# A change to a kernel

A Trainium2 kernel in raw Bass. Each change is traced through the code before it is run; then its result is given, and at the end why.

## The inputs

From the reference program:

~~~python
D_MODEL = 1024
BATCH = 1
SEQ = 256
DEPTH = 2
CHUNK = 64
N_META = 16
N_PAD = CHUNK - N_META
N_MIXERS = 2
RMS_EPS = 1e-6
L2_EPS = 1e-6
GDN_QK_HEADS = 8
GDN_V_HEADS = 16
GDN_HEAD_DIM = 128
GDN_CONV = 4
GDN_KEY_DIM = GDN_QK_HEADS * GDN_HEAD_DIM
GDN_VAL_DIM = GDN_V_HEADS * GDN_HEAD_DIM
GDN_QKV_DIM = 2 * GDN_KEY_DIM + GDN_VAL_DIM
GDN_IN = GDN_QKV_DIM + GDN_VAL_DIM + 2 * GDN_V_HEADS
ML_HEADS = 4
ML_QK_DIM = 128
ML_V_DIM = 256
ML_GATE_CAP = 15.0
ML_QK_TOT = ML_HEADS * ML_QK_DIM
ML_V_TOT = ML_HEADS * ML_V_DIM
ML_IN = 2 * ML_QK_TOT + 2 * ML_V_TOT + 2 * ML_HEADS
FFN_DIM = 2816
FFN_CONV = 3
N_GDN_LAYERS = (DEPTH + 1) // 2
N_ML_LAYERS = DEPTH // 2
CONV_WIDTH = 512
CONV_K = 3
SWA_HEADS = 8
SWA_KV_HEADS = 2
SWA_HEAD_DIM = 64
WINDOW = 128
SWA_BLOCK = 128
GLA_HEADS = 4
GLA_DK = 64
GLA_DV = 128
GLA_GATE_RANK = 16
GLA_GATE_TAU = 16.0
GLA_CHUNK = 64
MLA_HEADS = 4
MLA_Q_RANK = 256
MLA_KV_RANK = 128
MLA_NOPE = 64
MLA_ROPE = 32
MLA_V = 128
MLA_BLOCK = 128
def setup_inputs(seed=0):
    out = dict(first_inputs(seed))
    for name, value in second_inputs(seed + 1).items():
        if name != "x":
            out[name + "_2"] = value
    return out
def setup_inputs(seed=0):
    import zlib
    import numpy as np
    out = dict(_drawn_inputs(seed))
    spreads = {}
    factors = {'ev_sinks_2': 8.0,
     'od_gla_w_gate_2': 3.784,
     'od_gla_b_gate_2': 8.0,
     'od_gla_norm_g_2': 8.0,
     'od_mla_q_norm_g_2': 8.0,
     'od_mla_kv_norm_g_2': 8.0}
    for name, (base, spread) in spreads.items():
        noise = np.random.default_rng([zlib.crc32(name.encode()), seed]).standard_normal(out[name].shape)
        drawn = base * np.exp(spread * noise) if base else spread * noise
        out[name] = __import__('jax').numpy.asarray(drawn.astype(out[name].dtype))
    for name, factor in factors.items():
        out[name] = (out[name] * factor).astype(out[name].dtype)
    return out
~~~

## The kernel

This version passes the check below. Parts that the changes do not touch are left out, as marked.

~~~python
from contextlib import ExitStack
import numpy as np
import concourse.bass as bass
from concourse import mybir
from concourse.alu_op_type import AluOpType as ALU
F32 = mybir.dt.float32
F32R = mybir.dt.float32r
ACT = mybir.ActivationFunctionType
AX = mybir.AxisListType.X
P = 128
D = 1024
KC = D // P
N_META, SEQ = 16, 256
T1 = N_META + SEQ
T2 = SEQ
# ... lines 16 to 18 left out
GK, GV, GD = 8, 16, 128
CHUNKS = ((0, T1 % P), (T1 % P, P), (T1 % P + P, P))
NCH, HEAD_T = len(CHUNKS), T1 % P
LEVELS = [1 << s for s in range(1, HEAD_T.bit_length() - 1)]
NF = NCH - 1
GROWS = 48
# ... lines 25 to 29 left out
FC = FF // P
# ... lines 31 to 33 left out
SLOTS = 4
AHEAD = 3
# ... lines 36 to 42 left out
    def mark(self, name):
        self.seen += 1
        base, turns = self.loop or (0, 1)
        self.table[name] = (base, self.seen, turns)
        return self.sem, 1
    def repeat(self, turns):
        return _Repeat(self, turns)
    def at(self, name, i=None):
        if not self.counted and name not in self.table:
            return self.sem, 1
        base, seen, turns = self.table[name]
        per_turn = self.table.get(("per turn", base), 0)
        if i is None:
            return self.sem, base + (turns - 1) * per_turn + seen
        return self.sem, i * per_turn + (base + seen)
class _Repeat:
    def __init__(self, steps, turns):
        self.steps, self.turns = steps, turns
# ... lines 61 to 91 left out
PHASES = [("gdn_in", "tiles", 48), ("gdn_out", "wide", 16), ("up0", "tiles", 44), ("down0", "wide", 22),
          ("ml_in", "tiles", 25), ("ml_out", "wide", 8), ("up1", "tiles", 44), ("down1", "wide", 22),
          ("ev_in", "tiles", 18), ("ev_out", "wide", 8), ("up2", "tiles", 44), ("down2", "wide", 22),
          ("od_in", "tiles", 17), ("od_out", "wide", 8), ("up3", "tiles", 44), ("down3", "wide", 22)]
FIRST_BLOCK, _n = {}, 0
for _name, _kind, _count in PHASES:
    FIRST_BLOCK[_name] = _n
    _n += _count
NBLOCKS = _n
COUNT = {n: c for n, _, c in PHASES}
# ... lines 102 to 140 left out
def lay_out(a):
# ... lines 142 to 146 left out
    def ffn(gate, up, down):
        both = np.stack([gate.reshape(D, FC, P), up.reshape(D, FC, P)], 2).reshape(D, 2 * f)
        return [tile_blocks(both), wide_blocks(down)]
# ... lines 150 to 158 stand in the diff
    u = a["ffn_w_up"]
    stream += ffn(u[0, :, :f], u[0, :, f:], a["ffn_w_down"][0])
    mlg = np.zeros((D, P), np.float32)
    mlg[:, 0:4], mlg[:, 32:36] = mw[:, 3072:3076], mw[:, 3076:3080]
    stream += [tile_blocks(np.concatenate([mlg, mw[:, :3072]], 1)), wide_blocks(a["ml_w_out"][0])]
# ... lines 164 to 176 left out
    def rows(v):
# ... lines 178 to 182 left out
    for n in range(2):
        cw = np.concatenate([a["ffn_conv_w"][n], a["ffn_conv_b"][n][None]], 0)
        both = np.stack([cw[:, :f].reshape(4, FC, P), cw[:, f:].reshape(4, FC, P)], 2).reshape(4, 2 * f)
        put(f"ffn{n}", per_tile(both))
    put("ev_conv", per_tile(a["ev_conv_w_2"][0]))
# ... lines 188 to 200 left out
    gates = np.concatenate([gw[:, 6160:], gw[:, 6144:6160], gw[:, 6160:]], 1)
# ... lines 202 to 214 left out
def build(nc, stream, params, consts, mla, hs_in, out, table):
# ... lines 216 to 230 left out
    xf, xs = shared("xf", [P, 2 * KC, T1], "xs", [P, 2 * KC, T1])
    y = sb("y", [P, KC, T1])
    sq = sb("sq", [P, KC, T1])
    rs, rsr = shared("rs", [P, 2, T1], "rsr", [P, 2, T1])
# ... lines 235 to 240 left out
    big, hf = shared("big", [P, 48, T1], "hf", [P, 48, T1])
    mix = sb("mix", [P, KC, T1])
    cv = sb("cv", [P, 8, T1])
    work = sb("work", [P, WORK])
    bank = [ctx.enter_context(nc.psum_tensor(f"bank{i}", [P, 512], F32)) for i in range(8)]
    def pv(name, k=0, n=1, rows=P):
        lo = AT[name][0] + k
        return par[0:rows, lo:lo + n]
    def cn(name, rows=P, lo=0, cols=None):
        a, b = CAT[name]
        return con[0:rows, a + lo:a + lo + cols if cols else b]
    ones, ident = cn("ones"), cn("ident")
# ... lines 253 to 257 left out
    block_split = sem("block_split")
    block_used = sem("block_used")
    bank_free = sem("bank_free")
# ... lines 261 to 263 left out
    def S(phase, engine):
        key = f"{phase}_{engine}"
        if key not in steps:
            steps[key] = Steps(sem(key), table, key)
        return steps[key]
# ... lines 269 to 282 left out
    def split_hi(act, n, i=0):
        s = n % SLOTS
        act.wait_ge(block_loaded[s], i * (16 * 8 // SLOTS) + 16 * (n // SLOTS + 1))
        if n >= SLOTS:
            act.wait_ge(block_used, i * 8 + (n - SLOTS + 1))
        nc.scalar.activation(whi[:, s, :], raw[:, s, :], ACT.Copy).then_inc(hi_split, 1)
    def split_lo(dve, n, i=0):
        s = n % SLOTS
        dve.wait_ge(hi_split, i * 8 + (n + 1))
        nc.vector.tensor_tensor(wlo[:, s, :], raw[:, s, :], whi[:, s, :].bitcast(F32), ALU.subtract).then_inc(block_split, 1)
    def fourth(phase):
        return FIRST_BLOCK[phase] + AHEAD
    def split_all(engine, split, phase, lo=0, count=None):
        b0 = FIRST_BLOCK[phase] + AHEAD + lo
        n = min(count or COUNT[phase] - lo, NBLOCKS - b0)
        if n >= 16:
            with engine.Fori(0, n // 8) as i:
                for j in range(8):
                    split(engine, b0 + j, i)
        for j in range(n // 8 * 8 if n >= 16 else 0, n):
            split(engine, b0 + j)
    def three(out_, slot, c, hi, lo, start, stop):
        w = slice(c * P, (c + 1) * P)
        nc.tensor.matmul(out_, whi[:, slot, w], hi, start=start, stop=False)
        nc.tensor.matmul(out_, whi[:, slot, w], lo, start=False, stop=False)
        return nc.tensor.matmul(out_, wlo[:, slot, w], hi, start=False, stop=stop)
    def pe_tiles(pe, phase, g0, name, count=None, meanwhile=lambda k: None):
        b0, n = FIRST_BLOCK[phase], count or COUNT[phase]
        T = width(phase)
        mm = nc.tensor.matmul
        for k in range(KC + 1):
            if k < KC:
                w = slice(k * P, (k + 1) * P)
                pe.wait_ge(*S("norm", "act").at(f"{name}_hi{k}"))
                for j in range(AHEAD):
                    o, s = rhs_out(g0 + j, phase), (b0 + j) % SLOTS
                    if k == 0:
                        pe.wait_ge(block_split, b0 + j + 1)
                        pe.wait_ge(bank_free, g0 + j + 1)
                    mm(o, whi[:, s, w], xs[:, k, 0:T], start=(k == 0), stop=False)
                    mm(o, wlo[:, s, w], xs[:, k, 0:T], start=False, stop=False)
            if k:
                meanwhile(k - 1)
                w = slice((k - 1) * P, k * P)
                pe.wait_ge(*S("norm", "dve").at(f"{name}_lo{k - 1}"))
                for j in range(AHEAD):
                    last = mm(rhs_out(g0 + j, phase), whi[:, (b0 + j) % SLOTS, w], xs[:, KC + k - 1, 0:T], start=False, stop=(k == KC))
                    if k == KC:
                        last.then_inc(block_used, 1)
        def tile(j, i=0):
            g = g0 + j
            pe.wait_ge(block_split, i * 8 + (b0 + j + 1))
            pe.wait_ge(bank_free, i * 8 + (g + 1))
            for k in range(KC):
# ... lines 337 to 345 stand in the diff
        if FIRST_BLOCK[phase] < FIRST_BLOCK["ev_in"]:
            return T1
        return TB if phase in ("up2", "od_in", "up3") else T2
    def rhs_out(g, phase):
        return bank[g % 8][:, 0:width(phase)]
    def wide_done(engine, phase, m):
        if m < 7:
            engine.wait_ge(*S("wide", "pe").at(f"{phase}_m{m}"))
        else:
            engine.wait_ge(block_used, used_after(phase))
    def pe_wide(pe, phase, g0, ready, bank_ready=lambda pe, b: None):
        b0, n = FIRST_BLOCK[phase], COUNT[phase]
        T = T1 if b0 < FIRST_BLOCK["ev_in"] else T2
        def rows(k, i=None):
            at = k if i is None else i * 8 + k
            lo = n + k if i is None else i * 8 + (n + k)
            pe.wait_ge(block_split, (0 if i is None else i * 8) + (b0 + k + 1))
            ready(pe, k, i)
            for m in range(8):
                if k == 0 and i is None:
                    pe.wait_ge(bank_free, g0 + m + 1)
                    bank_ready(pe, (g0 + m) % 8)
                last = three(rhs_out(g0 + m, phase), (b0 + k) % SLOTS, m, hf[:, at, 0:T], hf[:, lo, 0:T], k == 0, k == n - 1)
                if i is None and k == n - 1 and m < 7:
                    last.then_inc(*S("wide", "pe").mark(f"{phase}_m{m}"))
            last.then_inc(block_used, 1)
        if n == 22:
            rows(0)
            with pe.Fori(0, 2) as i:
                for k in range(1, 9):
                    rows(k, i)
            for k in range(17, 22):
                rows(k)
        else:
            for k in range(n):
                rows(k)
# ... lines 382 to 387 left out
    def act_scale(act, name, g, dst, T, count, eps):
        act.wait_ge(*S("norm", "pe").at(name))
        nc.scalar.activation(dst, bank[g % 8][:, 0:T], ACT.Ln, bias=eps, scale=1.0 / count).then_inc(bank_free, 1)
        act.wait_ge(bank_free, 8 + g + 1)
        nc.scalar.activation(dst, dst, ACT.Exp, scale=-0.5).then_inc(*S("norm", "act").mark(f"{name}_scale"))
# ... lines 393 to 414 left out
    def mix_act(act, name, src, n, ready):
        ready(act)
        for k in range(n):
            nc.scalar.activation(hf[:, k, 0:src(k).shape[1]], src(k), ACT.Copy).then_inc(*S("norm", "act").mark(f"{name}_hi{k}"))
    def mix_dve(dve, name, src, n, ready):
        ready(dve)
        for k in range(n):
            T = src(k).shape[1]
            dve.wait_ge(*S("norm", "act").at(f"{name}_hi{k}"))
            nc.vector.tensor_tensor(hf[:, n + k, 0:T], src(k), hf[:, k, 0:T].bitcast(F32), ALU.subtract
                                    ).then_inc(*S("norm", "dve").mark(f"{name}_lo{k}"))
# ... lines 426 to 428 left out
        for _ in range(n):
# ... lines 430 to 447 left out
    def post_act(act, name, g, phase):
        for m in range(KC):
# ... lines 450 to 457 stand in the diff
            dve.wait_ge(*S("norm", "act").at(f"{name}_{m}"))
            nc.vector.tensor_scalar(y[:, m, :], bank[(g - 8 + m) % 8][:, 0:T1], pv("norm_w", row * KC + m), None, ALU.mult).then_inc(bank_free, 1)
        scaled(0)
        for m in range(1, FIRST_SUM):
# ... lines 462 to 464 left out
            nc.vector.tensor_tensor(sq[:, 0, :], sq[:, 0, :], sq[:, m, :], ALU.add).then_inc(*v.mark(f"{name}_sum{m}"))
        for m in range(1, AHEAD + 2):
            scaled(m)
        split()
        for m in range(AHEAD + 2, KC):
# ... lines 470 to 475 stand in the diff
        dve.wait_ge(*v.at(f"{name}_y{m}"))
        nc.vector.tensor_tensor(hs[:, m, :], hs[:, m, :], y[:, m, :], ALU.add).then_inc(*v.mark(f"{name}_h{m}"))
    def pair_sum(dve, name, m, T):
        v = S("norm", "dve")
        dve.wait_ge(*S("norm", "act").at(f"{name}_{m}"))
        nc.vector.tensor_tensor(sq[:, m, 0:T], sq[:, m - 1, 0:T], sq[:, m, 0:T], ALU.add).then_inc(*v.mark(f"{name}_pair{m}"))
# ... lines 482 to 536 left out
        for tap in range(1, taps):
# ... lines 538 to 550 left out
    def pairs(engine, pair, steps_=None):
# ... lines 552 to 568 left out
    TAIL = 4
    w_bias = head_v[:, 0:8]
    def ffn_act(act, f, g0):
        st, v, b0, c0 = S("ffn", "act"), S("ffn", "dve"), FIRST_BLOCK[f"up{f}"], CONV0[f"up{f}"]
# ... lines 573 to 595 left out
    def ffn_dve(dve, f, g0):
        st, a_, b0 = S("ffn", "dve"), S("ffn", "act"), FIRST_BLOCK[f"up{f}"]
        T = T1 if f < 2 else T2
# ... lines 599 to 618 left out
    def ffn_pool(pool, f, g0):
        st, T = S("ffn", "pool"), T1 if f < 2 else T2
        def pair(j, i, base):
# ... lines 622 to 626 left out
            if f < 2:
                pool.wait_ge(*S("ffn", "act").at(f"silu{f}_{base}_{j}", i))
                nc.gpsimd.tensor_tensor(h, cv[:, 2 * j, 0:T], h, ALU.mult).then_inc(*st.mark(f"h{f}_{base}_{j}"))
                pool.wait_ge(*st.at(f"h{f}_{base}_{j}", i))
            else:
                pool.wait_ge(bank_free, ii * 8 + (8 + g0 + base + 2 * j + 2))
            nc.gpsimd.tensor_copy(hi, h).then_inc(*st.mark(f"hi{f}_{base}_{j}"))
            pool.wait_ge(*st.at(f"hi{f}_{base}_{j}", i))
            nc.gpsimd.tensor_tensor(lo, h, hi.bitcast(F32), ALU.subtract).then_inc(conv_taken, 2)
# ... lines 636 to 639 left out
            pe.wait_ge(conv_taken, c if i is None else i * 16 + c)
        return ready
    G, _g = {}, 0
# ... lines 643 to 649 stand in the diff
    def used_after(phase):
        return FIRST_BLOCK[phase] + COUNT[phase]
    at = lambda ap, c: ap[:, CHUNKS[c][0]:CHUNKS[c][0] + CHUNKS[c][1]]
    wk = lambda lo, n: work[:, lo:lo + n]
    flat = lambda ap: ap.rearrange("p a b -> p (a b)")
    over = lambda ap, n: ap.unsqueeze(1).to_broadcast([ap.shape[0], n, ap.shape[1]])
    alone = lambda ap, n: ap.unsqueeze(2).to_broadcast([ap.shape[0], ap.shape[1], n])
# ... lines 657 to 689 left out
    G_tok, bias, el, eG, gt = (tabs[:, NCH * GROWS + n * NCH * GV:NCH * GROWS + (n + 1) * NCH * GV] for n in range(5))
# ... lines 691 to 709 left out
    def gdn_gates_act(act):
        g, a_ = G["gdn_g"], S("gdn", "act")
        A = nc.scalar.activation
        rows = lambda name: pv(name, rows=GROWS)
# ... lines 714 to 719 left out
        A(row_t, row_t, ACT.Exp, scale=-1.0).then_inc(*a_.mark("e"))
        act.wait_ge(*a_.at("e"))
        A(row_t, row_t, ACT.Ln, bias=1.0).then_inc(*a_.mark("softplus"))
# ... lines 723 to 726 left out
        v, a_ = S("gdn", "dve"), S("gdn", "act")
# ... lines 728 to 732 left out
        pl, c0 = S("gdn", "pool"), CONV0["gdn_in"]
# ... lines 734 to 740 left out
        W = par[:, lo:lo + 128].rearrange("p (t k) -> p t k", k=4)
        return [(bank[(G["gdn_in"] + 2 * j + a) % 8], 2 * j + a, W[:, i * 8 + (2 * j + a), :]) for a in range(2)]
    def gdn_in_dve(dve):
        st_, g0, b0 = S("gin", "dve"), G["gdn_in"], FIRST_BLOCK["gdn_in"]
# ... lines 745 to 751 left out
        st_, g0, b0, c0 = S("gin", "act"), G["gdn_in"], FIRST_BLOCK["gdn_in"], CONV0["gdn_in"]
# ... lines 753 to 778 left out
        m, v, a_, pl = S("gdn", "pe"), S("gdn", "dve"), S("gdn", "act"), S("gdn", "pool")
# ... lines 780 to 1071 left out
        m, v, a_, pl = S("gdn", "pe"), S("gdn", "dve"), S("gdn", "act"), S("gdn", "pool")
        A = nc.scalar.activation
# ... lines 1074 to 1082 left out
        A(rk_row, rk_row, ACT.Exp, scale=-0.5).then_inc(*a_.mark("rk"))
# ... lines 1084 to 1247 left out
        m, v, a_, pl = S("gdn", "pe"), S("gdn", "dve"), S("gdn", "act"), S("gdn", "pool")
        tt, ts, stt = nc.vector.tensor_tensor, nc.vector.tensor_scalar, nc.vector.scalar_tensor_tensor
# ... lines 1250 to 1413 left out
        nc.vector.tensor_tensor(hf[:, 16 + k, :], big[:, 32 + k, :], hf[:, k, :].bitcast(F32), ALU.subtract).then_inc(*S("norm", "dve").mark(f"gdn_lo{k}"))
# ... lines 1415 to 1418 left out
        m, v, a_, pl = S("gdn", "pe"), S("gdn", "dve"), S("gdn", "act"), S("gdn", "pool")
        tt = nc.gpsimd.tensor_tensor
# ... lines 1421 to 1467 left out
    vt = work[:, 3640:4408].rearrange("p (b d) -> p b d", b=3)
# ... lines 1469 to 1471 left out
        A = nc.scalar.activation
# ... lines 1473 to 1478 left out
        A(i_row, i_row, ACT.Identity, bias=pv("ml_ib", rows=MH)).then_inc(*s.mark("ib"))
        A(f_row, f_row, ACT.Identity, bias=pv("ml_fb", rows=MH)).then_inc(*s.mark("fb"))
        act.wait_ge(*s.at("fb"))
        A(i_row, i_row, ACT.Tanh, scale=1.0 / GATE_CAP).then_inc(*s.mark("i"))
        A(f_row, f_row, ACT.Tanh, scale=1.0 / GATE_CAP).then_inc(*s.mark("tf"))
# ... lines 1484 to 1487 left out
        A(s_row, s_row, ACT.Exp, scale=-GATE_CAP).then_inc(*s.mark("ef"))
        act.wait_ge(*s.at("ef"))
        A(s_row, s_row, ACT.Ln, bias=1.0).then_inc(*s.mark("lf"))
# ... lines 1491 to 1503 left out
        b0, g0 = FIRST_BLOCK["ml_in"], G["ml_in"]
# ... lines 1505 to 1510 left out
        s, a_ = S("ml", "dve"), S("ml", "act")
        ts, stt, tt = nc.vector.tensor_scalar, nc.vector.scalar_tensor_tensor, nc.vector.tensor_tensor
# ... lines 1513 to 1533 left out
        mx = scan(dve, s, "m", f_row, t4_row, ALU.max, T1, lambda n: ml_tile_dve(dve, between[n]) if n in between else None)
# ... lines 1535 to 1540 left out
        g0, b0, a_ = G["ml_in"], FIRST_BLOCK["ml_in"], S("ml", "act")
# ... lines 1542 to 1549 left out
        m, v, a_, pl = S("ml", "pe"), S("ml", "dve"), S("ml", "act"), S("ml", "pool")
# ... lines 1551 to 1556 left out
        def weights(h):
            if h:
                pe.wait_ge(*v.at(f"P{h - 1}"))
                pe.wait_ge(*a_.at(f"em{h - 1}"))
            else:
                pe.wait_ge(*v.at("ctok"))
            sel = ident[0:MH, h:h + 1].to_broadcast([MH, P])
            mm(bank[0][:, 0:T1], sel, cmax_row, start=True, stop=True)
            mm(bank[1][:, 0:T1], sel, m_row, start=True, stop=True).then_inc(*m.mark(f"rows{h}"))
            for b, (lo, n) in enumerate(JB):
                last = mm(bank[2][0:n, OFF[b]:OFF[b] + T1 - lo], big[:, 4 + h, lo:lo + n], big[:, h, lo:T1], start=True, stop=True)
            last.then_inc(*m.mark(f"S{h}"))
# ... lines 1569 to 1599 left out
        m, v, a_ = S("ml", "pe"), S("ml", "dve"), S("ml", "act")
        A = nc.scalar.activation
        def weights(h):
            act.wait_ge(*m.at(f"rows{h}"))
            if h > 1:
                act.wait_ge(*v.at(f"den{h - 2}"))
            A(em[h % 2], bank[1][:, 0:T1], ACT.Exp, scale=-1.0).then_inc(*a_.mark(f"em{h}"))
            act.wait_ge(*v.at(f"Z{h}"))
            A(zbuf[:, 0:416], zbuf[:, 0:416], ACT.Exp, scale=-1.0).then_inc(*a_.mark(f"Ea{h}"))
            A(zbuf[0:16, 416:432], zbuf[0:16, 416:432], ACT.Exp, scale=-1.0).then_inc(*a_.mark(f"E{h}"))
# ... lines 1610 to 1638 left out
        m, v, a_ = S("ml", "pe"), S("ml", "dve"), S("ml", "act")
        ts, stt, tt = nc.vector.tensor_scalar, nc.vector.scalar_tensor_tensor, nc.vector.tensor_tensor
# ... lines 1641 to 1644 left out
        def weights(h):
            dve.wait_ge(*m.at(f"rows{h}"))
            if h:
                dve.wait_ge(*v.at(f"P{h - 1}"))
            for b, (lo, n) in enumerate(JB):
                ts(zbuf[0:n, OFF[b]:OFF[b] + T1 - lo], bank[0][0:n, lo:T1], work[0:n, 2180 + 4 * b + h:2181 + 4 * b + h], 0.0,
                   ALU.subtract, ALU.max).then_inc(*v.mark(f"Z{h}" if b == 2 else f"Z{h}{b}"))
            dve.wait_ge(*m.at(f"S{h}"))
            dve.wait_ge(*a_.at(f"E{h}"))
            if h > 1:
                dve.wait_ge(*m.at(f"n{h - 2}2"))
            tt(pbuf[h % 2][:, 0:416], zbuf[:, 0:416], bank[2][:, 0:416], ALU.mult).then_inc(*v.mark(f"Pa{h}"))
            tt(pbuf[h % 2][0:16, 416:432], zbuf[0:16, 416:432], bank[2][0:16, 416:432], ALU.mult).then_inc(*v.mark(f"P{h}"))
# ... lines 1658 to 1677 left out
        v, pl = S("ml", "dve"), S("ml", "pool")
# ... lines 1679 to 1683 left out
    X = lambda k: hs[:, k, N_META:T1]
# ... lines 1685 to 1696 left out
        name, g, a_ = f"ln{n}", G[f"lm{n}"], S("norm", "act")
# ... lines 1698 to 1710 left out
    def ln_dve(dve, n, which, layer, phase, wide, split):
        name, g = f"ln{n}", G[f"lm{n}"]
        st, a_ = S("norm", "dve"), S("norm", "act")
        stt = nc.vector.scalar_tensor_tensor
# ... lines 1715 to 1752 left out
    def residual_dve(dve, n, which, layer):
        st = S("norm", "dve")
        dve.wait_ge(*S("norm", "act").at(f"ln{n}v_scale"))
        for m in range(KC):
            nc.vector.scalar_tensor_tensor(yt(m), yt(m), pv(which, 2 * layer * KC + m), rs[:, 0, 0:T2], ALU.mult, ALU.mult
                                           ).then_inc(*st.mark(f"ln{n}_g{m}"))
    def residual_act(act, n, which, layer):
        for m in range(KC):
# ... lines 1761 to 1772 stand in the diff
        for t, (fn, scale) in enumerate(OD_KINDS):
            bk, wb = bank[(g0 + t) % 8], w_bias[:, t % 8:t % 8 + 1]
            split_hi(act, b0 + t + TAIL)
            act.wait_ge(*v.at(f"u{t}"))
            nc.scalar.activation(wb, bk[:, T2:T2 + 1], ACT.Copy, scale=scale).then_inc(*a_.mark(f"wb{t}"))
            act.wait_ge(*a_.at(f"wb{t}"))
            nc.scalar.activation(big[:, t, 0:T2], bk[:, 0:T2], fn, scale=scale, bias=wb).then_inc(bank_free, 1)
    def od_in_dve(dve):
        g0, b0, v = G["od_in"], FIRST_BLOCK["od_in"], S("od", "dve")
        dve.wait_ge(*S("norm", "act").at("ln1v_scale"))
        for t in range(COUNT["od_in"]):
            u = bank[(g0 + t) % 8][:, 0:T2]
            dve.wait_ge(block_used, b0 + t + 1)
            nc.vector.tensor_tensor(u, u, rs[:, 0, 0:T2], ALU.mult).then_inc(*v.mark(f"u{t}"))
# ... lines 1787 to 1797 left out
    vswa = spare[:, 1024:1280].rearrange("p (b d) -> p b d", b=2)
# ... lines 1799 to 1801 left out
    def attn_pe(pe, ph, units, vtok, meanwhile=lambda n: None):
        m, v, a_ = S(ph, "pe"), S(ph, "dve"), S(ph, "act")
        mm = nc.tensor.matmul
        U = len(units)
        for n in range(QB):
            W = 128 * (n + 1)
            per = 512 // W
# ... lines 1809 to 1833 left out
    def attn_act(act, ph, U, sink, slot, meanwhile=lambda n: None):
        m, v, a_ = S(ph, "pe"), S(ph, "dve"), S(ph, "act")
        A = nc.scalar.activation
        for n in range(QB):
            W = 128 * (n + 1)
            for us in halves(U):
                act.wait_ge(*v.at(f"e{n}_{us[0]}"))
                if sink:
                    es = st8(2)[:, us[0]:us[-1] + 1]
                    A(es, es, ACT.Exp).then_inc(*a_.mark(f"es{n}_{us[0]}"))
                for u in us:
                    p = probs[:, u * W:(u + 1) * W]
                    A(p, p, ACT.Exp, bias=st8(1)[:, u:u + 1]).then_inc(*a_.mark(f"e{n}_{u}"))
            meanwhile(2 * n)
            order = sorted(range((n + 1) * U // 4), key=lambda t: t * 4 % U)
            for t in order:
                act.wait_ge(*m.at(f"t{n}_{t}"))
                A(ptr[:, t * 512:(t + 1) * 512], bank[t][:, :], ACT.Copy).then_inc(*a_.mark(f"t{n}_{t}"))
            meanwhile(2 * n + 1)
            act.wait_ge(*m.at(f"o{n}"))
            A(mix[:, slot:slot + 4, n * 128:(n + 1) * 128], bank[7][:, :].rearrange("p (t i) -> p t i", t=4), ACT.Copy
              ).then_inc(*a_.mark(f"out{n}"))
    def attn_dve(dve, ph, U, scale, mask, sink, meanwhile=lambda n: None):
        m, v, a_ = S(ph, "pe"), S(ph, "dve"), S(ph, "act")
        ts, stt, tt = nc.vector.tensor_scalar, nc.vector.scalar_tensor_tensor, nc.vector.tensor_tensor
        for n in range(QB):
            W = 128 * (n + 1)
            per = 512 // W
            pr = probs[:, 0:U * W].rearrange("p (u w) -> p u w", u=U)
            mk = (mask if n else mask[:, 128:256]).unsqueeze(1).to_broadcast([P, per, W])
# ... lines 1864 to 1868 left out
            for us in halves(U):
                w = slice(us[0], us[-1] + 1)
                mx, ng, es = (st8(k)[:, w] for k in range(3))
                nc.vector.reduce_max(mx, pr[:, w, :], axis=AX).then_inc(*v.mark(f"mx{n}_{us[0]}"))
                dve.wait_ge(*v.at(f"mx{n}_{us[0]}"))
                if sink:
                    tt(mx, mx, pv("sinks", 0, 8)[:, w], ALU.max).then_inc(*v.mark(f"ms{n}_{us[0]}"))
                    dve.wait_ge(*v.at(f"ms{n}_{us[0]}"))
                    tt(es, pv("sinks", 0, 8)[:, w], mx, ALU.subtract).then_inc(*v.mark(f"es{n}_{us[0]}"))
                ts(ng, mx, -1.0, None, ALU.mult).then_inc(*v.mark(f"e{n}_{us[0]}"))
            meanwhile(2 * n)
            for us in halves(U):
                w = slice(us[0], us[-1] + 1)
                es, sm, rc = (st8(k)[:, w] for k in range(2, 5))
                dve.wait_ge(*a_.at(f"e{n}_{us[-1]}"))
                nc.vector.reduce_sum(sm, pr[:, w, :], axis=AX).then_inc(*v.mark(f"sm{n}_{us[0]}"))
                dve.wait_ge(*v.at(f"sm{n}_{us[0]}"))
                if sink:
                    tt(sm, sm, es, ALU.add).then_inc(*v.mark(f"sd{n}_{us[0]}"))
                    dve.wait_ge(*v.at(f"sd{n}_{us[0]}"))
                nc.vector.reciprocal(rc, sm).then_inc(*v.mark(f"r{n}_{us[0]}"))
# ... lines 1890 to 1934 stand in the diff
    LA, LB, RR = (xf[:, 2 * s:2 * s + 2, 0:T2] for s in range(3))
    LB_SUM = LA if (T2 - 1).bit_length() % 2 == 0 else LB
# ... lines 1937 to 1945 left out
    def gla_scores_pe(pe, parts):
        mm = nc.tensor.matmul
        for part in parts:
# ... lines 1949 to 1951 left out
            for h in range(4):
                t, a = divmod(h, 2)
                rows = slice(64 * a, 64 * a + 64)
# ... lines 1955 to 1968 left out
        A, v, a_ = nc.scalar.activation, S("gla", "dve"), S("gla", "act")
# ... lines 1970 to 1980 left out
        v, tt = S("gla", "dve"), nc.vector.tensor_tensor
# ... lines 1982 to 2003 left out
        m, v, a_ = S("gla", "pe"), S("gla", "dve"), S("gla", "act")
# ... lines 2005 to 2012 left out
        last = mm(bank[4][:, 0:T2], ones, csq[2], start=True, stop=True)
# ... lines 2014 to 2030 left out
        m, a_ = S("gla", "pe"), S("gla", "act")
        A = nc.scalar.activation
# ... lines 2033 to 2042 left out
        A(LB, LB, ACT.Exp, scale=-1.0).then_inc(*a_.mark("e"))
        act.wait_ge(*a_.at("e"))
        A(LB, LB, ACT.Ln, bias=1.0).then_inc(*a_.mark("ln"))
# ... lines 2046 to 2060 left out
        m, v, a_, pl = S("gla", "pe"), S("gla", "dve"), S("gla", "act"), S("gla", "pool")
        ts, stt, tt = nc.vector.tensor_scalar, nc.vector.scalar_tensor_tensor, nc.vector.tensor_tensor
# ... lines 2063 to 2092 left out
        a_, pl = S("gla", "act"), S("gla", "pool")
# ... lines 2094 to 2115 left out
        m, v, a_ = S("mla", "pe"), S("mla", "dve"), S("mla", "act")
# ... lines 2117 to 2141 left out
        m, a_ = S("mla", "pe"), S("mla", "act")
        A = nc.scalar.activation
# ... lines 2144 to 2150 left out
        m, a_ = S("mla", "pe"), S("mla", "act")
# ... lines 2152 to 2159 left out
    def mla_norm_dve(dve):
        v, a_ = S("mla", "dve"), S("mla", "act")
        stt, tt = nc.vector.scalar_tensor_tensor, nc.vector.tensor_tensor
# ... lines 2163 to 2172 left out
    def mla_dve(dve):
# ... lines 2174 to 2176 left out
        for h in range(4):
# ... lines 2178 to 2183 left out
            tt(qrot[h], qrot[h], tmp96, ALU.add).then_inc(*v.mark(f"q{h}"))
# ... lines 2185 to 2192 left out
    eps_1 = con_eps[:, 0:1]
    eps_o = con_eps[:, 1:2]
    eps_ln = con_eps[:, 2:3]
    block = ctx.enter_context(nc.Block())
# ... lines 2197 to 2205 stand in the diff
    mix1 = lambda k: mix[:, k, :]
    mix2 = lambda k: mix[:, k, 0:T2]
    @block.sync
# ... lines 2209 to 2212 left out
    def _(pool):
        nc.gpsimd.memset(con_eps[:, 2:3], LN_EPS).then_inc(*S("init", "pool").mark("epsln"))
        nc.gpsimd.memset(con_eps[:, 0:1], RMS_EPS).then_inc(*S("init", "pool").mark("eps"))
        nc.gpsimd.memset(con_eps[:, 1:2], RMS_EPS * GD * L2_EPS).then_inc(*S("init", "pool").mark("epsq"))
        gdn_squares_pool(pool)
        gdn_pool(pool)
# ... lines 2219 to 2225 stand in the diff
    @block.scalar
    def _(act):
# ... lines 2228 to 2230 left out
        pre_act(act, "pre0", G["pre0"], lambda act, m: None, lambda: [split_hi(act, n) for n in range(AHEAD)])
# ... lines 2232 to 2251 left out
        mix_act(act, "ml", mix1, 8, lambda e: e.wait_ge(*S("ml", "dve").at("o31")))
# ... lines 2253 to 2258 left out
        split_all(act, split_hi, "down1", 1, COUNT["down1"] - 2)
        nc.scalar.preload_act_table_set(LN_EXP)
        post_act(act, "post3", G["post3"], "down1")
        last_act(act, "post3", "b2")
# ... lines 2263 to 2269 stand in the diff
        nc.scalar.preload_act_table_set(SILU)
        ffn_act(act, 2, G["up2"])
        residual_act(act, 0, "ln_mix", 0)
        split_all(act, split_hi, "down2", 1)
        nc.scalar.preload_act_table_set(LN_EXP)
        ln_act(act, 1, "ln_ffn", 0, 'od_in')
        act.wait_ge(block_used, used_after("down2"))
# ... lines 2277 to 2294 left out
    def _(dve):
# ... lines 2296 to 2314 left out
        mix_dve(dve, "ml", mix1, 8, lambda e: e.wait_ge(*S("ml", "dve").at("o31")))
        split_all(dve, split_lo, "ml_out", 1, COUNT["ml_out"] - 2)
        post_dve(dve, "post2", G["post2"], 5, lambda: split_lo(dve, used_after("ml_out") + AHEAD - 1))
        next_dve(dve, "post2", "pre3", 6, "up1")
        ffn_dve(dve, 1, G["up1"])
# ... lines 2320 to 2328 stand in the diff
        residual_dve(dve, 0, "ln_mix", 0)
        split_all(dve, split_lo, "down2", 1, COUNT["down2"] - 2)
        ln_dve(dve, 1, "ln_ffn", 0, 'od_in', "down2", lambda: split_lo(dve, used_after("down2") + AHEAD - 1))
# ... lines 2332 to 2342 left out
    def _(pe):
# ... lines 2344 to 2355 left out
        pe_tiles(pe, "ml_in", G["ml_in"], "pre2", None, in_wave("pre2"))
        ml_pe(pe)
        pe_wide(pe, "ml_out", G["ml_out"], mix_ready("ml"))
        post_pe(pe, "post2", G["post2"])
# ... lines 2360 to 2368 stand in the diff
        ln_pe(pe, 1)
        pe_tiles(pe, "od_in", G["od_in"], "ln1", None, ln_wave(1))
        odd_pe(pe)
        pe_wide(pe, "od_out", G["od_out"], mix_ready("od"))
# ... lines 2373 to 2393 left out
~~~

## The check

Each version is built for the chip and then run in the instruction-level simulator with its race detector on. The run must end, and the outputs must be finite and agree with the reference within bounds. A version can fail by a data race, a semaphore race, a deadlock, NaN or inf, wrong values, a read of memory that it has not written, or a refusal by the build. The simulator fills memory that was never written with NaN and refuses most reads of bytes that still belong to an earlier tile.

## Change 1, to the kernel above

~~~diff
--- before.py
+++ after.py
@@ -150,9 +150,11 @@
     ev, od = a["ev_w_in_2"][0], a["od_w_in_2"][0]
     heads = np.arange(1536, 2048).reshape(8, 64)
     order = np.concatenate([np.r_[heads[t], heads[t + 4]] for t in range(4)])
-    evw = np.concatenate([ev[:, :1536], ev[:, order], ev[:, 2048:]], 1)
+    gates, values, inputs = (ev[:, 512 * s:512 * s + 512] for s in range(3))
+    both = np.stack([values.reshape(D, 4, P), inputs.reshape(D, 4, P)], 2).reshape(D, 1024)
+    evw = np.concatenate([ev[:, order], ev[:, 2048:], both, gates], 1)
     evo = a["ev_w_out_2"][0]
-    evo = np.concatenate([evo[:512], evo[order - 1024]], 0)
+    evo = np.concatenate([evo[order - 1024], evo[:512]], 0)
     kr = od[:, 1936:1968]
     none = np.zeros((D, 48), np.float32)
     odw = np.concatenate([od[:, :1024], od[:, 1040:1936], od[:, 1024:1040], none, kr, none[:, :32]] + [kr[:, SWAP]] * 4, 1)
@@ -337,9 +339,10 @@
                 last = three(rhs_out(g, phase), (b0 + j) % SLOTS, k, xs[:, k, 0:T], xs[:, KC + k, 0:T], k == 0, k == KC - 1)
             last.then_inc(block_used, 1)
         turns = (n - AHEAD) // 8
-        with pe.Fori(0, turns) as i:
-            for j in range(AHEAD, AHEAD + 8):
-                tile(j, i)
+        if turns:
+            with pe.Fori(0, turns) as i:
+                for j in range(AHEAD, AHEAD + 8):
+                    tile(j, i)
         for j in range(AHEAD + turns * 8, n):
             tile(j)
     def width(phase):
@@ -450,8 +453,10 @@
             wide_done(act, phase, m)
             nc.scalar.activation(sq[:, m, :], bank[(g - 8 + m) % 8][:, 0:T1], ACT.Square).then_inc(*S("norm", "act").mark(f"{name}_{m}"))
         split_hi(act, used_after(phase) + AHEAD - 1)
-        act.wait_ge(bank_free, 8 + g)
-        act_scale(act, name, g, rs[:, 1, :], T1, D, eps_1)
+        act.wait_ge(*S("norm", "pe").at(name))
+        nc.scalar.activation(rs[:, 1, :], bank[g % 8][:, 0:T1], ACT.Ln, bias=eps_1, scale=1.0 / D).then_inc(*S("norm", "act").mark(f"{name}_ln"))
+        act.wait_ge(*S("norm", "act").at(f"{name}_ln"))
+        nc.scalar.activation(rs[:, 1, :], rs[:, 1, :], ACT.Exp, scale=-0.5).then_inc(*S("norm", "act").mark(f"{name}_scale"))
     def post_dve(dve, name, g, row, split):
         v = S("norm", "dve")
         def scaled(m):
@@ -470,6 +475,7 @@
             scaled(m)
         dve.wait_ge(bank_free, 8 + g)
         dve.wait_ge(*S("norm", "act").at(f"{name}_scale"))
+        nc.vector.memset(w_bias[:, 0:1], 0.0).then_inc(bank_free, 1)
     def add_y(dve, name, m):
         v = S("norm", "dve")
         nc.vector.tensor_tensor(y[:, m, :], y[:, m, :], rs[:, 1, :], ALU.mult).then_inc(*v.mark(f"{name}_y{m}"))
@@ -643,7 +649,7 @@
     for name, n in (("pre0", 1), ("gdn_g", 1), ("gdn_in", 32), ("gdn_out", 8), ("post0", 1), ("pre1", 1), ("up0", 44), ("down0", 8),
                     ("post1", 1), ("pre2", 1), ("ml_in", 25), ("ml_out", 8), ("post2", 1), ("pre3", 1), ("up1", 44),
                     ("down1", 8), ("post3", 1),
-                    ("ev_in", 18), ("ev_out", 8), ("lm0", 1), ("lv0", 1), ("up2", 44), ("down2", 8), ("lm1", 1), ("lv1", 1),
+                    ("ev_in", 6), ("ev_out", 8), ("lm0", 1), ("lv0", 1), ("up2", 44), ("down2", 8), ("lm1", 1), ("lv1", 1),
                     ("od_in", 17), ("od_out", 8), ("lm2", 1), ("lv2", 1), ("up3", 44), ("down3", 8), ("lm3", 1), ("lv3", 1)):
         G[name] = _g
         _g += n
@@ -1761,12 +1767,13 @@
             act.wait_ge(*S("norm", "dve").at(f"ln{n}_g{m}"))
             nc.scalar.activation(X(m), yt(m), ACT.Identity, bias=pv(which, (2 * layer + 1) * KC + m)).then_inc(*S("norm", "act").mark(f"ln{n}_x{m}"))
     PHASE_BEFORE = {"up2": "ev_out", "od_in": "down2", "up3": "od_out"}
+    EV_FIRST = 6
     def ev_in_act(act):
         g0, b0 = G["ev_in"], FIRST_BLOCK["ev_in"]
-        for t in range(COUNT["ev_in"]):
+        for t in range(EV_FIRST):
             split_hi(act, b0 + t + TAIL)
             act.wait_ge(block_used, b0 + t + 1)
-            nc.scalar.activation(big[:, t, 0:T2], bank[(g0 + t) % 8][:, 0:T2], ACT.Copy).then_inc(bank_free, 1)
+            nc.scalar.activation(big[:, 12 + t, 0:T2], bank[(g0 + t) % 8][:, 0:T2], ACT.Copy).then_inc(bank_free, 1)
     OD_KINDS = [(ACT.Identity, 0.125)] * 2 + [(ACT.Identity, 1.0)] * 6 + [(ACT.Silu, 1.0)] * 4 + [(ACT.Identity, 1.0)] * 5
     def od_in_act(act):
         g0, b0, a_, v = G["od_in"], FIRST_BLOCK["od_in"], S("od", "act"), S("od", "dve")
@@ -1890,45 +1897,222 @@
                 dve.wait_ge(*v.at(f"r{n}_{us[0]}"))
                 tt(pr[:, w, :], pr[:, w, :], rc.unsqueeze(2).to_broadcast([P, len(us), W]), ALU.mult).then_inc(*v.mark(f"p{n}_{us[0]}"))
             meanwhile(2 * n + 1)
-    def swa_units():
-        return [(big[64 * a:64 * a + 64, 12 + t, 0:T2], big[64 * a:64 * a + 64, 16, 0:T2]) for a in range(2) for t in range(4)]
-    def swa_v(u, j):
-        a, t = divmod(u, 4)
-        return bank[7][64 * a:64 * a + 64, t * 128:(t + 1) * 128], vswa[:, j, 64 * a:64 * a + 64]
+    JOBS = ((0, range(8)), (1, range(0, 4)), (1, range(4, 8)))
+    SCORE_BANKS = ((0, 1), (2, 3), (0, 1))
+    swa_p = [wk(1024 * j, 1024) for j in range(3)]
+    swa_t = [wk(3072 + 1024 * j, 1024) for j in range(3)]
+    swa_s = lambda j, k: wk(6144 + 40 * j + 8 * k, len(JOBS[j][1]))
+    def swa_scores(pe, j):
+        n, us = JOBS[j]
+        W = 128 * (n + 1)
+        per = 512 // W
+        if j == 0:
+            pe.wait_ge(bank_free, 8 + G["ev_out"])
+        if j == 2:
+            pe.wait_ge(*S("swa", "act").at("t0_1"))
+        for i, u in enumerate(us):
+            a, t = divmod(u, 4)
+            rows = slice(64 * a, 64 * a + 64)
+            last = nc.tensor.matmul(bank[SCORE_BANKS[j][i // per]][:, i % per * W:i % per * W + W], big[rows, 12 + t, n * 128:(n + 1) * 128],
+                                    big[rows, 16, 0:W], start=True, stop=True)
+        last.then_inc(*S("swa", "pe").mark(f"s{j}"))
+    def swa_transposes(pe, j):
+        n, us = JOBS[j]
+        W, U = 128 * (n + 1), len(us)
+        pe.wait_ge(*S("swa", "dve").at(f"p{j}"))
+        for t in range(8):
+            kb, i = divmod(t, U)
+            last = nc.tensor.transpose(bank[SCORE_BANKS[j][t // 4]][:, t % 4 * 128:t % 4 * 128 + 128],
+                                       swa_p[j][:, i * W + kb * 128:i * W + kb * 128 + 128], ident)
+            if t % 4 == 3:
+                last.then_inc(*S("swa", "pe").mark(f"t{j}_{t // 4}"))
+    def swa_values(pe, j):
+        n, us = JOBS[j]
+        U = len(us)
+        pe.wait_ge(*S("swa", "act").at(f"t{j}_1"))
+        for i, u in enumerate(us):
+            a, t = divmod(u, 4)
+            rows = slice(64 * a, 64 * a + 64)
+            for kb in range(n + 1):
+                s = kb * U + i
+                last = nc.tensor.matmul(bank[7 - n][rows, t * 128:(t + 1) * 128], vswa[:, kb, rows], swa_t[j][:, s * 128:s * 128 + 128],
+                                        start=(kb == 0), stop=(kb == n))
+        last.then_inc(*S("swa", "pe").mark(f"o{j}"))
+    def ev_tile_pe(pe, j):
+        n = FIRST_BLOCK["ev_in"] + j
+        pe.wait_ge(block_split, n + 1)
+        if j < EV_FIRST + 2:
+            pe.wait_ge(bank_free, 8 + G["ev_out"])
+        else:
+            pe.wait_ge(*S("ev", "act" if j < 16 and j % 2 == 0 else "dve").at(f"tile{j - 2}"))
+        for k in range(KC):
+            last = three(bank[4 + j % 2][:, 0:T2], n % SLOTS, k, xs[:, k, 0:T2], xs[:, KC + k, 0:T2], k == 0, k == KC - 1)
+        last.then_inc(block_used, 1)
+    def even_banks_read(pe, b):
+        if b in (4, 5):
+            pe.wait_ge(*S("ev", "dve").at(f"tile{12 + b}"))
     def even_pe(pe):
-        m = S("swa", "pe")
+        ev_tile_pe(pe, 6)
         pe.wait_ge(bank_free, 8 + G["ev_out"])
-        for j in range(2):
-            last = nc.tensor.transpose(bank[6][:, j * 128:(j + 1) * 128], big[:, 17, j * 128:(j + 1) * 128], ident)
-        last.then_inc(*m.mark("vt"))
-        attn_pe(pe, "swa", swa_units(), swa_v)
+        for b in range(2):
+            last = nc.tensor.transpose(bank[6][:, b * 128:(b + 1) * 128], big[:, 17, b * 128:(b + 1) * 128], ident)
+        last.then_inc(*S("swa", "pe").mark("vt"))
+        swa_scores(pe, 0)
+        ev_tile_pe(pe, 7)
+        swa_scores(pe, 1)
+        ev_tile_pe(pe, 8)
+        swa_transposes(pe, 0)
+        ev_tile_pe(pe, 9)
+        swa_values(pe, 0)
+        swa_scores(pe, 2)
+        ev_tile_pe(pe, 10)
+        swa_transposes(pe, 1)
+        ev_tile_pe(pe, 11)
+        swa_values(pe, 1)
+        ev_tile_pe(pe, 12)
+        swa_transposes(pe, 2)
+        ev_tile_pe(pe, 13)
+        swa_values(pe, 2)
+        for j in range(14, 18):
+            ev_tile_pe(pe, j)
     def even_act(act):
-        act.wait_ge(*S("swa", "pe").at("vt"))
-        nc.scalar.activation(vswa, bank[6][:, 0:256].rearrange("p (b d) -> p b d", b=2), ACT.Copy).then_inc(*S("swa", "act").mark("vt"))
-        attn_act(act, "swa", 8, True, 4)
-    def even_pool(pool):
-        pl = S("swa", "pool")
-        pool.wait_ge(bank_free, 8 + G["ev_out"])
+        v, m, a_ = S("swa", "dve"), S("swa", "pe"), S("swa", "act")
+        A = nc.scalar.activation
+        b0 = FIRST_BLOCK["ev_in"]
+        def tile(j):
+            split_hi(act, b0 + j + TAIL)
+            if j < 14 and j % 2 == 0:
+                act.wait_ge(block_used, b0 + j + 1)
+                A(cv[:, (j - 6) // 2, 0:T2], bank[4][:, 0:T2], ACT.Copy).then_inc(*S("ev", "act").mark(f"tile{j}"))
+        def exps(j):
+            n, us = JOBS[j]
+            W = 128 * (n + 1)
+            act.wait_ge(*v.at(f"e{j}"))
+            for i in range(len(us)):
+                p = swa_p[j][:, i * W:(i + 1) * W]
+                A(p, p, ACT.Exp, bias=swa_s(j, 1)[:, i:i + 1]).then_inc(*a_.mark(f"e{j}_{i}"))
+            A(swa_s(j, 2), swa_s(j, 2), ACT.Exp).then_inc(*a_.mark(f"e{j}"))
+        def transposed(j):
+            for t in range(2):
+                act.wait_ge(*m.at(f"t{j}_{t}"))
+                A(swa_t[j][:, 512 * t:512 * t + 512], bank[SCORE_BANKS[j][t]][:, :], ACT.Copy).then_inc(*a_.mark(f"t{j}_{t}"))
+        def out_(j):
+            n, us = JOBS[j]
+            rows = slice(0, P) if n == 0 else slice(us[0] * 16, us[0] * 16 + 64)
+            act.wait_ge(*m.at(f"o{j}"))
+            A(mix[rows, 0:4, n * 128:(n + 1) * 128], bank[7 - n][rows, :].rearrange("p (t i) -> p t i", t=4), ACT.Copy).then_inc(*a_.mark(f"o{j}"))
+        def high(k):
+            A(hf[:, k, 0:T2], mix[:, k, 0:T2], ACT.Copy).then_inc(*S("norm", "act").mark(f"ev_hi{k}"))
+        act.wait_ge(*m.at("vt"))
+        A(vswa, bank[6][:, 0:256].rearrange("p (b d) -> p b d", b=2), ACT.Copy).then_inc(*a_.mark("vt"))
+        tile(6)
+        exps(0)
+        tile(7)
+        tile(8)
+        transposed(0)
+        tile(9)
+        exps(1)
+        out_(0)
+        tile(10)
+        transposed(1)
+        tile(11)
+        exps(2)
+        out_(1)
+        tile(12)
+        transposed(2)
+        tile(13)
+        out_(2)
+        act.wait_ge(*a_.at("o2"))
+        for k in range(4):
+            high(k)
         for t in range(4):
-            nc.gpsimd.tensor_tensor(cv[:, t, 0:T2], big[:, 4 + t, 0:T2], big[:, 8 + t, 0:T2], ALU.mult).then_inc(*pl.mark(f"z{t}"))
+            tile(14 + t)
+            act.wait_ge(*S("ev", "dve").at(f"tile{14 + t}"))
+            high(4 + t)
+    def even_dve(dve):
+        v, m, a_, e = S("swa", "dve"), S("swa", "pe"), S("swa", "act"), S("ev", "dve")
+        ts, stt, tt = nc.vector.tensor_scalar, nc.vector.scalar_tensor_tensor, nc.vector.tensor_tensor
+        b0 = FIRST_BLOCK["ev_in"]
+        mask, sinks = cn("swa_mask"), pv("sinks", 0, 8)
+        def tile(j):
+            split_lo(dve, b0 + j + TAIL)
+            if j < 14 and j % 2:
+                z = cv[:, (j - 7) // 2, 0:T2]
+                dve.wait_ge(block_used, b0 + j + 1)
+                dve.wait_ge(*S("ev", "act").at(f"tile{j - 1}"))
+                tt(z, z, bank[5][:, 0:T2], ALU.mult).then_inc(*e.mark(f"tile{j}"))
+            if j >= 14:
+                dve.wait_ge(block_used, b0 + j + 1)
+                dve.wait_ge(*v.at(f"z{j - 14}_2"))
+                tt(mix[:, 4 + j - 14, 0:T2], cv[:, 4 + j - 14, 0:T2], bank[4 + j % 2][:, 0:T2], ALU.mult).then_inc(*e.mark(f"tile{j}"))
+        def taps(t):
+            o, z = cv[:, 4 + t, 0:T2], cv[:, t, 0:T2]
+            w = [pv("ev_conv", 3 * t + 2 - tap) for tap in range(3)]
+            dve.wait_ge(*e.at(f"tile{7 + 2 * t}"))
+            ts(o, z, w[0], None, ALU.mult).then_inc(*v.mark(f"z{t}_0"))
+            for tap in (1, 2):
+                dve.wait_ge(*v.at(f"z{t}_{tap - 1}"))
+                stt(o[:, tap:], z[:, 0:T2 - tap], w[tap], o[:, tap:], ALU.mult, ALU.add).then_inc(*v.mark(f"z{t}_{tap}"))
+        def masked(j):
+            n, us = JOBS[j]
+            W, U = 128 * (n + 1), len(us)
+            per = 512 // W
+            pr = swa_p[j].rearrange("p (u w) -> p u w", u=U)
+            mk = (mask if n else mask[:, 128:256]).unsqueeze(1).to_broadcast([P, per, W])
+            mx, ng, es = (swa_s(j, k) for k in range(3))
+            sk = sinks[:, us[0]:us[-1] + 1]
+            dve.wait_ge(*m.at(f"s{j}"))
+            for b in range(2):
+                stt(pr[:, b * per:(b + 1) * per, :], bank[SCORE_BANKS[j][b]][:, :].rearrange("p (u w) -> p u w", u=per), 64 ** -0.5, mk,
+                    ALU.mult, ALU.add).then_inc(*v.mark(f"s{j}_{b}"))
+            dve.wait_ge(*v.at(f"s{j}_1"))
+            nc.vector.reduce_max(mx, pr, axis=AX).then_inc(*v.mark(f"mx{j}"))
+            dve.wait_ge(*v.at(f"mx{j}"))
+            tt(mx, mx, sk, ALU.max).then_inc(*v.mark(f"ms{j}"))
+            dve.wait_ge(*v.at(f"ms{j}"))
+            tt(es, sk, mx, ALU.subtract).then_inc(*v.mark(f"es{j}"))
+            ts(ng, mx, -1.0, None, ALU.mult).then_inc(*v.mark(f"e{j}"))
+        def weights(j):
+            n, us = JOBS[j]
+            W, U = 128 * (n + 1), len(us)
+            pr = swa_p[j].rearrange("p (u w) -> p u w", u=U)
+            es, sm, rc = (swa_s(j, k) for k in range(2, 5))
+            dve.wait_ge(*a_.at(f"e{j}"))
+            nc.vector.reduce_sum(sm, pr, axis=AX).then_inc(*v.mark(f"sm{j}"))
+            dve.wait_ge(*v.at(f"sm{j}"))
+            tt(sm, sm, es, ALU.add).then_inc(*v.mark(f"sd{j}"))
+            dve.wait_ge(*v.at(f"sd{j}"))
+            nc.vector.reciprocal(rc, sm).then_inc(*v.mark(f"r{j}"))
+            dve.wait_ge(*v.at(f"r{j}"))
+            tt(pr, pr, alone(rc, W), ALU.mult).then_inc(*v.mark(f"p{j}"))
+        def low(k):
+            dve.wait_ge(*S("norm", "act").at(f"ev_hi{k}"))
+            tt(hf[:, 8 + k, 0:T2], mix[:, k, 0:T2], hf[:, k, 0:T2].bitcast(F32), ALU.subtract).then_inc(*S("norm", "dve").mark(f"ev_lo{k}"))
+        tile(6)
+        masked(0)
+        tile(7)
+        weights(0)
+        tile(8)
+        masked(1)
+        tile(9)
+        weights(1)
+        taps(0)
+        tile(10)
+        masked(2)
+        tile(11)
+        weights(2)
+        taps(1)
+        tile(12)
+        taps(2)
+        tile(13)
+        taps(3)
+        tile(14)
+        for k in range(4):
+            low(k)
         for t in range(4):
-            pool.wait_ge(*S("swa", "dve").at(f"z{t}_2"))
-            nc.gpsimd.tensor_tensor(mix[:, t, 0:T2], cv[:, 4 + t, 0:T2], big[:, t, 0:T2], ALU.mult).then_inc(*pl.mark(f"y{t}"))
-    def even_dve(dve):
-        v, pl = S("swa", "dve"), S("swa", "pool")
-        def conv_taps(taps):
-            for tap in taps:
-                for t in range(4):
-                    w = pv("ev_conv", 3 * t + 2 - tap)
-                    o, z = cv[:, 4 + t, 0:T2], cv[:, t, 0:T2]
-                    if tap == 0:
-                        dve.wait_ge(*pl.at(f"z{t}"))
-                        nc.vector.tensor_scalar(o, z, w, None, ALU.mult).then_inc(*v.mark(f"z{t}_0"))
-                    else:
-                        dve.wait_ge(*v.at(f"z{t}_{tap - 1}"))
-                        nc.vector.scalar_tensor_tensor(o[:, tap:], z[:, 0:T2 - tap], w, o[:, tap:], ALU.mult, ALU.add
-                                                       ).then_inc(*v.mark(f"z{t}_{tap}"))
-        attn_dve(dve, "swa", 8, 64 ** -0.5, cn("swa_mask"), True, lambda n: conv_taps(((0,), (1, 2), (), ())[n]))
+            if t:
+                tile(14 + t)
+            low(4 + t)
     GR, NG = 16, T2 // 16
     PH = 64 // GR
     GLA_PARTS = ((0, 1), (2, 3), (4, 5), ())
@@ -2197,9 +2381,6 @@
     xk = lambda k: y[:, k, :]
     def mix_ready(name):
         return lambda pe, k, i: pe.wait_ge(*S("norm", "dve").at(f"{name}_lo{k}"))
-    def even_done(e):
-        e.wait_ge(*S("swa", "pool").at("y3"))
-        e.wait_ge(*S("swa", "act").at("out1"))
     def odd_done(e):
         e.wait_ge(*S("gla", "dve").at("o3"))
         e.wait_ge(*S("mla", "act").at("out1"))
@@ -2219,7 +2400,6 @@
         ffn_pool(pool, 0, G["up0"])
         ml_pool(pool)
         ffn_pool(pool, 1, G["up1"])
-        even_pool(pool)
         ffn_pool(pool, 2, G["up2"])
         odd_pool(pool)
         ffn_pool(pool, 3, G["up3"])
@@ -2263,7 +2443,6 @@
         ev_in_act(act)
         nc.scalar.preload_act_table_set(LN_EXP)
         even_act(act)
-        mix_act(act, "ev", mix2, 8, even_done)
         split_all(act, split_hi, "ev_out", 1)
         nc.scalar.preload_act_table_set(LN_EXP)
         ln_act(act, 0, "ln_mix", 0, 'up2')
@@ -2320,9 +2499,8 @@
         split_all(dve, split_lo, "down1", 1, COUNT["down1"] - 2)
         post_dve(dve, "post3", G["post3"], 7, lambda: split_lo(dve, used_after("down1") + AHEAD - 1))
         last_dve(dve, "post3", "b2")
-        split_all(dve, split_lo, "ev_in", 1, COUNT["ev_in"])
+        split_all(dve, split_lo, "ev_in", 1, EV_FIRST)
         even_dve(dve)
-        mix_dve(dve, "ev", mix2, 8, even_done)
         split_all(dve, split_lo, "ev_out", 1, COUNT["ev_out"] - 2)
         ln_dve(dve, 0, "ln_mix", 0, 'up2', "ev_out", lambda: split_lo(dve, used_after("ev_out") + AHEAD - 1))
         ffn_dve(dve, 2, G["up2"])
@@ -2360,9 +2538,9 @@
         pe_tiles(pe, "up1", G["up1"], "pre3", None, in_wave("pre3"))
         pe_wide(pe, "down1", G["down1"], ffn_ready(1))
         post_pe(pe, "post3", G["post3"])
-        pe_tiles(pe, "ev_in", G["ev_in"], "b2")
+        pe_tiles(pe, "ev_in", G["ev_in"], "b2", EV_FIRST)
         even_pe(pe)
-        pe_wide(pe, "ev_out", G["ev_out"], mix_ready("ev"))
+        pe_wide(pe, "ev_out", G["ev_out"], mix_ready("ev"), even_banks_read)
         ln_pe(pe, 0)
         pe_tiles(pe, "up2", G["up2"], "ln0", None, ln_wave(0))
         pe_wide(pe, "down2", G["down2"], ffn_ready(2))
~~~

### Trace

1. The diff, in order.
- `lay_out`: `ev_in` columns become q (4 tiles), k, v, eight alternating values/inputs, four gates; `evo` rows become attention first, convolution second.
- `pe_tiles`: `Fori` is skipped at zero turns.
- `post_act`/`post_dve`: Ln counts on `norm_act`; a DVE `memset` of `w_bias[:, 0:1]` supplies that `bank_free` increment.
- `G["ev_in"]` goes 18 to 6, moving all later g by -12.
- `ev_in_act`: six tiles into `big[:, 12..17]`.
- New `swa_*`, `ev_tile_pe`, `even_pe/act/dve`: banks 0-7, `work` 0..6264, `cv`, `mix`, `hf`.
- Removed: `even_done`, `even_pool`, `mix_act/mix_dve("ev")`. `split_all` and `pe_tiles` take six; `pe_wide` gets `even_banks_read`.

2. Columns. Old `big` 0..3 gated, 4..7 times 8..11 made z. Now values are ev[:, 512:1024], inputs 1024:1536, stacked to (D,4,2,P), so tiles 6,8,10,12 are values and 7,9,11,13 inputs. Tile 7 goes to `cv[:, 0]`, tile 13 to `cv[:, 3]`. Gates 14..17 multiply `cv[:, 4..7]`. Mix 0..3 now holds attention, 4..7 convolution, and `evo` is swapped alike. The later `gates = np.concatenate` rebinds the name; the new value is consumed already in `evw`.

3. Post norm. Does any bank reader lose its guard? For post3, g=185, bank 1. The eight `scaled` increments bring `bank_free` to 193; the memset follows the wait on `{name}_scale`, which follows Ln, and gives 194 = 8+186. So bank 1 is released only after its reader. Ln overwrites `rs[:, 1, :]`; its old reader is the previous `add_y`, before the DVE sums which feed PE's statistic, which Ln waits on. Exp waits on Ln's own mark, needed because FIFO issue does not make a result visible.

4. Is `w_bias[:, 0:1]` live at the memset? `w_bias = head_v[:, 0:8]` is a bias scratch that ACT fills in `od_in_act` before use; ACT's older uses precede `{name}_scale`. Later ACT writes come behind PE tiles gated by DVE marks after the memset. The gdn reads of `head_v` are left out, but post0 runs after `gdn_out`.

5. Counts. G: pre0 0, gdn_in 2, gdn_out 34, post0 42, up0 44, down0 88, ml_in 98, ml_out 123, up1 133, down1 177, post3 185, ev_in 186, ev_out 192, up2 202, od_in 256. The six tiles use banks 2..7. After their ACT copies `bank_free` is 200, exactly `8 + G["ev_out"]`. `ev_out` waits 193..200. Later phases take g modulo 8 in the printed lines; the fixed banks of `odd_pe` are largely left out, while `od_out` still waits on `od_lo0`.

6. Blocks. With b=FIRST_BLOCK["ev_in"], `ev_in_act` splits b+4..b+9; DVE `split_all(..., 1, 6)` splits the same. `tile(6)` starts b+10 and `tile(17)` ends b+21. `ev_out` continues at b+18+3+1 = b+22. No block is missed. `pe_tiles` count 6: three ahead, turns (6-3)//8=0, then tiles 3..5.

7. Bank 4/5 reuse. Tile 8 waits ACT `tile6`, tile 9 DVE `tile7`; middle, tile 12 waits ACT `tile10`; tile 14 ACT `tile12`, tile 15 DVE `tile13`; j=16 switches to DVE `tile14`, tile 17 DVE `tile15`. Each names the actual reader.

8. Attention banks. Job 0: eight 128-wide scores in banks 0,1. Job 1: four 256-wide in 2,3. Job 2: 0,1 after `t0_1`. Does a bank mix row tiles, which may collide? Bank 0 of job 0 has only a=0, bank 1 only a=1; job 1 is all a=0 and job 2 all a=1. Between them stand waits. Transposes wait `p{j}`, after DVE read the scores.

9. Values. Job 1 column t=7: kb=1, i=3, matching `s = kb * U + i`=7. Bank 6 first holds the v transpose; values 1 waits `t1_1`, later on ACT than the read marked `vt`. Job 2 writes rows 64..127 of bank 6; its wait `t2_1` follows `out_(1)`. The start flag clears bits over the bank and quadrant (the Trainium skill, PSUM page), but each kb pair finishes before the next t starts, so no open sum is lost. Output rows `us[0]*16`=64 fit a=1.

10. Softmax. `es`, `ng` and `mx` use separate 8-column strips; last end is 6144+120=6264. DVE waits `e{j}`, marked after the sink Exp and all units. Sinks 4:8 match job 2. Same-engine dependencies each carry a wait.

11. Could the interleaving lock? DVE `tile(7)` needs ACT `tile(7)`, behind `exps(0)`, which needs `masked(0)`, earlier on DVE. ACT `transposed(0)` needs PE after tile 8 and `p0`; DVE `weights(0)` precedes its `tile(8)`. Middle: ACT `exps(2)` needs `masked(2)`, behind DVE `tile(10)`, needing ACT's split 10, issued. PE tile 12 needs split count b+13, from DVE `tile(8)`. PE T2 needs `p2`: DVE `tile(11)` needs ACT's split 11, before `exps(2)`. Tail: PE tile 16 waits DVE `tile14`, which needs ACT's `split_hi(b+18)`, requiring tile 14 used; tile 17 needs count b+18 from DVE `tile(13)`. Everything advances.

12. Convolution. `taps(0)` waits `tile7`, `taps(3)` waits `tile13`; each tap waits the former. DVE tile j waits ACT `tile{j-1}` before multiplying `z` in place. DVE `tile(14)` waits `z0_2`.

13. `hf` shares bytes with `big`. `high(k)` writes 0..7, now unused. `low(4..7)` writes 12..15, the q tiles. Their PE readers end before `o2`, which ACT awaits before `high(0)`, and each low waits its high. `low(4+t)` reads mix written by DVE; `ev_hi{4+t}` follows ACT's wait on that mark.

14. `ev_out` entry. PE waits `ev_lo0`, hence `o2`, hence all ACT reads of banks 0-3, 6 and 7; DVE score reads are earlier still. Banks 4,5 may hold gates: `even_banks_read` maps 4 to `tile16` and 5 to `tile17`. Closed.

15. Removed pool work took its waits along. `ffn_pool` f=2 waits on absolute `bank_free` values computed from G, past these phases.

16. Storage. `xs` must now survive through tile 17. New scratch is `work`, `cv`, `mix`. `vswa` lies in `spare`, whose base is left out, as is WORK; overlap with `xs` or `swa_t` cannot be judged from printed lines.

17. Weighing: no fault emerges. The riskiest new access is `ev_out` writing banks 4/5 beside the gate reads, closed by `tile{12 + b}`; the unseen `spare` base is the remaining doubt. The forecast is a pass.

Verdict before the run: it passes the check (chance of passing: 77 in 100).

### Result

The version passed the check. It also gave the right result on a Trainium2 chip.

## Why change 1 passed

A near version failed with a data race:

~~~text
PsumBankConflict: PSUM bank conflict (core 0): PE WRITE(bank4) and the earlier DVE READ(bank4) both use PSUM bank 4, partitions 0-31, and nothing orders them: the earlier instruction is DVE instruction #1190 and engine PE is only synchronized with DVE instructions through #1187.
Prior Instruction I-6002 : DVE TensorTensor wait:S[swa_dve]>=39 out=[dt.float32@mix_set+1632:[[2176, 128], [1, 256]]] in=[dt.float32@cv_set+1632:[[2176, 128], [1, 256]], dt.float32@bank4_set:[[512, 128], [1, 256]]] op=AluOpType.mult  update:S[ev_dve]++1
[cut]
~~~

From that version to this one:

~~~diff
--- before.py
+++ after.py
@@ -454,6 +454,8 @@
             nc.scalar.activation(sq[:, m, :], bank[(g - 8 + m) % 8][:, 0:T1], ACT.Square).then_inc(*S("norm", "act").mark(f"{name}_{m}"))
         split_hi(act, used_after(phase) + AHEAD - 1)
-        act.wait_ge(bank_free, 8 + g)
-        act_scale(act, name, g, rs[:, 1, :], T1, D, eps_1)
+        act.wait_ge(*S("norm", "pe").at(name))
+        nc.scalar.activation(rs[:, 1, :], bank[g % 8][:, 0:T1], ACT.Ln, bias=eps_1, scale=1.0 / D).then_inc(*S("norm", "act").mark(f"{name}_ln"))
+        act.wait_ge(*S("norm", "act").at(f"{name}_ln"))
+        nc.scalar.activation(rs[:, 1, :], rs[:, 1, :], ACT.Exp, scale=-0.5).then_inc(*S("norm", "act").mark(f"{name}_scale"))
     def post_dve(dve, name, g, row, split):
         v = S("norm", "dve")
@@ -474,4 +476,5 @@
         dve.wait_ge(bank_free, 8 + g)
         dve.wait_ge(*S("norm", "act").at(f"{name}_scale"))
+        nc.vector.memset(w_bias[:, 0:1], 0.0).then_inc(bank_free, 1)
     def add_y(dve, name, m):
         v = S("norm", "dve")
@@ -1946,4 +1949,7 @@
             last = three(bank[4 + j % 2][:, 0:T2], n % SLOTS, k, xs[:, k, 0:T2], xs[:, KC + k, 0:T2], k == 0, k == KC - 1)
         last.then_inc(block_used, 1)
+    def even_banks_read(pe, b):
+        if b in (4, 5):
+            pe.wait_ge(*S("ev", "dve").at(f"tile{12 + b}"))
     def even_pe(pe):
         ev_tile_pe(pe, 6)
@@ -2535,5 +2541,5 @@
         pe_tiles(pe, "ev_in", G["ev_in"], "b2", EV_FIRST)
         even_pe(pe)
-        pe_wide(pe, "ev_out", G["ev_out"], mix_ready("ev"))
+        pe_wide(pe, "ev_out", G["ev_out"], mix_ready("ev"), even_banks_read)
         ln_pe(pe, 0)
         pe_tiles(pe, "up2", G["up2"], "ln0", None, ln_wave(0))
~~~

The tightest place is the entry to `ev_out`. Its `g0` is 192, so m=4 writes bank 4 and m=5 writes bank 5, while the last gate tiles 16 and 17 sit in those banks until DVE multiplies them into `mix`.

The general waits do not cover those reads. `bank_free` reaches 200 before the attention section starts. `rows(0)` otherwise waits for a `block_split` count that the split in DVE `tile(14)` supplies, and for `ev_lo0`. DVE issues `low(0)` after `tile(14)` but before tiles 15, 16 and 17.

`even_banks_read` closes this. It waits for `tile{12 + b}`, which is `tile16` for bank 4 and `tile17` for bank 5, just before the first matmul into each bank.

The near version called `pe_wide` without it. The message's DVE reader writes `mix_set+1632`; 1632 = 6*272, so this is mix row 6, tile 16. PE was ordered only through #1187, likely `tile15`, the wait of PE's tile 17; `low(5)`, the split and `tile16` then give #1190.

The deciding rule is that two engines on one PSUM bank and quadrant must be ordered. It comes from the message and the PSUM page, which says the hardware raises an error and does not stall. The other differing hunks, on the norm scale, do not touch this pair.

The trace in hindsight. Step 14 decided it: it found the exposed gate banks and closed them with the right marks, 4 to `tile16` and 5 to `tile17`. Step 7 supplies the tile 17 wait on `tile15`.

Step 10's "last end is 6144+120=6264" is the end of the last reserved 8-column strip. Job 2 has four units, so the last view itself ends at 6144+80+32+4 = 6260. Nothing rests on the difference.

Step 4 rested on left-out `head_v` users, step 5 on the fixed banks of `odd_pe`, and step 16 on the base of `spare` and on WORK. The simulator pass settles these for this version as the checker sees them, and the chip run gave the right result too.

To carry over. When a phase moves its last PSUM readers off the shared release counter and past the first operand the next phase waits for, check each bank the next phase writes first against a wait on that bank's last reader.
